# A change to a kernel

A Trainium2 kernel in raw Bass. Each change is traced through the code before it is run; then its result is given, and at the end why.

## The inputs

From the reference program:

~~~python
D_MODEL = 1024
BATCH = 1
SEQ = 512
DEPTH = 2
DEC_BATCH = 8
DEC_SEQ = 8
PAST_LEN = 256
PAGE_SIZE = 128
N_A = DEPTH // 2
N_B = DEPTH - N_A
CONV_W = 31
N_HEADS = 16
N_KV = 4
GROUP = N_HEADS // N_KV
HEAD_DIM = D_MODEL // N_HEADS
KV_W = N_KV * HEAD_DIM
Q_W = N_HEADS * HEAD_DIM
L_CMP = 32
STRIDE = 16
CMP_R = L_CMP // STRIDE
CMP_HID = 2 * HEAD_DIM
L_SEL = 64
TOP_N = 16
WINDOW = 512
Q_BLK = 128
D_FF = (8 * D_MODEL + 3 * 256 - 1) // (3 * 256) * 256
N_MOD = 6 * DEPTH + 4
EPS = 1e-6
FORCE = 1e3
NEG = -1e30
kernel_name = 'yoco_conformer_nsa_decoder_step'
~~~

The reference program's inputs, by name, type and shape:

~~~text
x_prompt: float32 [1, 512, 1024]
x_sample: float32 [8, 8, 1024]
cache_kv: float32 [20, 128, 4, 4, 64]
page_table: int32 [8, 2]
state_win: float32 [8, 256, 2, 4, 64]
state_conv: float32 [1, 8, 30, 1024]
c_prompt: float32 [1, 1024]
c_sample: float32 [8, 1024]
w_ada: float32 [1024, 16384]
b_ada: float32 [16384]
norm_g: float32 [2, 2, 1024]
conv_w_pw1: float32 [1, 1024, 2048]
conv_b_pw1: float32 [1, 2048]
conv_w_dw: float32 [1, 31, 1024]
conv_b_dw: float32 [1, 1024]
conv_ln_g: float32 [1, 1024]
conv_ln_b: float32 [1, 1024]
conv_w_pw2: float32 [1, 1024, 1024]
ffn_w_up: float32 [2, 1024, 5632]
ffn_w_down: float32 [2, 2816, 1024]
kv_norm_g: float32 [1024]
w_kv: float32 [1024, 1536]
w_cmp1: float32 [2, 32, 64, 128]
w_cmp2: float32 [2, 128, 64]
pe_cmp: float32 [2, 32, 64]
nsa_w_in: float32 [1, 1024, 1072]
nsa_w_o: float32 [1, 1024, 1024]
final_norm_g: float32 [1024]
~~~

## The kernel

This version passes the check below. Parts that the changes do not touch are left out, as marked.

~~~python
from contextlib import ExitStack
import concourse.bass as bass
from concourse import mybir
F32 = mybir.dt.float32
F32R = mybir.dt.float32r
I32 = mybir.dt.int32
ACT = mybir.ActivationFunctionType
ALU = mybir.AluOpType
AX = mybir.AxisListType
P = 128
D = 1024
DC = D // P
TP = 512
NB, NT = 8, 8
TS = NB * NT
T = TP + TS
HT = T // 2
CW = 31
# ... lines 19 to 21 left out
NH, NKV, G, HD = 16, 4, 4, 64
LC, ST = 32, 16
NCP = (TP - LC) // ST + 1
PAST = 256
NCS = (PAST + NT - LC) // ST + 1
PG = 128
NPG = PAST // PG
EPS = 1e-6
SCALE = HD ** -0.5
NKS = PAST + TS
FAR = 1e32
SLOPES = [2.0 ** (-8.0 * (h + 1) / NH) for h in range(NH)]
R_NG, R_B1, R_BDW, R_LNG, R_LNB, R_KVG, R_FING, R_PE, R_END = 0, 32, 48, 56, 64, 72, 80, 88, 120
NORMS = [(R_NG, 0, 1), (R_NG + 8, 3, 4), (R_KVG, 12, 13), (R_NG + 16, 6, 7), (R_NG + 24, 9, 10), (R_FING, 14, 15)]
STAT_OF = [0, 1, 2, 2, 3, 4]
GATES = [2, 5, 5, 8, 11, 11]
UNITS = []
for _j in range(DC):
    UNITS += [("pw1", 0, DC, _j * P, P), ("pw1", 0, DC, D + _j * P, P)]
# ... lines 41 to 46 stand in the diff
        for p in range(FHC):
            out += [(f"up{layer}", 0, DC, hf * FH + p * P, P), (f"up{layer}", 0, DC, FF + hf * FH + p * P, P)]
        out += [(f"down{layer}", hf * FH, FHC, m * P, P) for m in range(DC)]
    return out
# ... lines 51 to 55 left out
UNITS += [("in", 0, DC, _m * P, P) for _m in range(DC)] + [("in", 0, DC, D, 3 * NH)]
# ... lines 57 to 62 left out
STEPS = (CW + 3) // 4
RING = 3
LOOP_PAIRS = 3
LOOPS = FHC // LOOP_PAIRS
assert 2 * LOOP_PAIRS % RING == 0
STRIP = 512
N_STRIP = 16 * D // STRIP
# ... lines 70 to 77 stand in the diff
SMP_FRONT = [2, 6, 7, 9, 10, 11, 12, 13]
SMP_BACK = [3, 8, 8, 10, 12, 12, 14, 15]
def KVI(n):
    return PROMPTS[n]
# ... lines 82 to 140 left out
def build(nc, a, o, c):
    ctx = ExitStack()
    with ctx:
        sems = {}
        def S(name):
            if name not in sems:
                sems[name] = ctx.enter_context(nc.semaphore(name))
            return sems[name]
        base = [(nc.sbuf_base + 31) // 32 * 32]
        def at(name, shape, off, dt=F32):
            return nc.alloc_sbuf_tensor_at(name, shape, dt, offset=off)
        def place(name, shape, dt=F32):
# ... lines 153 to 166 left out
        sqb = at("sqb", [P, DC, T], rH)
# ... lines 168 to 173 left out
        u_s = at("u_s", [P, DC, CW - 1 + NT, NB], rF + DC * (CW - 1 + TP) * 4)
        y = at("y", [P, DC, T], rF + (DC * (CW - 1 + TP) + DC * NB * (CW - 1 + NT)) * 4)
        assert DC * (CW - 1 + TP) + DC * NB * (CW - 1 + NT) + DC * T <= 2 * FHC * T
        us4 = at("us4", [P, 4, (CW - 1 + NT) * NB], rF + (DC * (CW - 1 + TP) + DC * NB * (CW - 1 + NT) + DC * T) * 4)
        assert (DC * (CW - 1 + TP) + DC * NB * (CW - 1 + NT) + DC * T + 4 * NB * (CW - 1 + NT)) <= 2 * FHC * T
        rows0 = at("rows0", [P, 5, P], rF + DC * (CW - 1 + TP) * 4 + DC * NB * (CW - 1 + NT) * 4)
# ... lines 180 to 217 left out
        assert o3 + 1312 <= rA + RING_ADA * 4 * STRIP * 4
# ... lines 219 to 230 left out
        r = at("r", [P, T], rR2)
        oTs = at("oTs", [P, DC, TS], rR2)
        rMu = region(T * 4)
        mu = at("mu", [P, T], rMu)
# ... lines 235 to 240 stand in the diff
        stage = at("stage", [P, 2, D], rG)
        P2 = at("P2", [P, 8, 2 * NKV, TP // 16], rG)
        vc_s = at("vc_s", [NCS, NB, NKV, HD], rG)
        taps4 = at("taps4", [P, 2, 4, STEPS, 32], rG)
        ident = place("ident", [P, P])
        ones = place("ones", [P, P])
        vT = place("vT", [P, R_END])
        wdT = place("wdT", [P, CW * DC])
# ... lines 249 to 252 left out
        sel = place("sel", [P, 1 + NB])
        sel32 = place("sel32", [P, 32])
        wd4 = place("wd4", [P, 4, STEPS, DC])
        peb = place("peb", [P, 2])
        acoef = place("acoef", [P, DC, 1 + NB])
        epst = place("epst", [P, 1])
# ... lines 259 to 261 left out
        tmask = place("tmask", [P, NT])
# ... lines 263 to 270 left out
        assert base[0] <= nc.sbuf_usable_end, (base[0], nc.sbuf_usable_end)
        ps = ctx.enter_context(nc.psum_tensor("ps", [P, 8, 512], F32))
        def tile(u, w=P):
            s = 2 * (u % RING)
            return ps[0:w, s:s + 2, 0:HT]
# ... lines 276 to 282 stand in the diff
        stats0 = ps[:, 4:6, 0:HT]
        raw_in = [S(f"raw_in{i}") for i in range(RING)]
        hi_ready, lo_ready = S("hi_ready"), S("lo_ready")
        tile_done, tile_free = S("tile_done"), S("tile_free")
        ada_in = [S(f"ada_in{i}") for i in range(3)]
        ada_used, ada_row, ada_tr, ada_ev = S("ada_used"), S("ada_row"), S("ada_tr"), S("ada_ev")
# ... lines 289 to 294 left out
        def load_unit(sp, u, shift=0):
            name, r0, K, c0, w = UNITS[u]
            slot = u % RING
            src = W[name][r0:r0 + K * P, :].rearrange("(c p) n -> p c n", p=P)
            sp.dma_start(raw[:, slot, 0:K, 0:w], src[:, :, bass.ds(c0 + shift, w)]).then_inc(raw_in[slot], 16)
        def load_ada(sp, n):
            if n >= RING_ADA:
                sp.wait_ge(ada_used, n - RING_ADA + 1)
            c0, k0 = n // 2 * STRIP, n % 2 * 4
            sp.dma_start(ada[:, n % RING_ADA], wada[:, k0:k0 + 4, c0:c0 + STRIP]).then_inc(ada_in[n % RING_ADA], 16)
        SPLIT_AHEAD = 3
# ... lines 306 to 310 left out
        win_rows = a["state_win"].rearrange("b (q e) t h d -> b q e (t h d)", e=2)
# ... lines 312 to 314 left out
        wss = o["win_sample"].rearrange("b s t h d -> b s (t h d)")
        CMP_PLAN = {0: [], 1: [], 2: [("bias", 0), ("turn", 0), ("turn", 1)], 3: [("turn", 2), ("turn", 3)],
# ... lines 317 to 324 left out
                mine = [b for b in range(NB) if TURN[("s_oturn", b, 0)] % 2 == par]
                if mine:
                    turned(eng, ("s_oturn", mine[-1], 0))
        block = ctx.enter_context(nc.Block())
# ... lines 329 to 357 stand in the diff
                load_ada(sp, n_ada)
                n_ada += 1
            u_next = RING
            for u in range(U_PW2):
                sp.wait_ge(lo_ready, u_next - RING + 1)
                load_unit(sp, u_next)
                u_next += 1
                for _k in range(2 * STRIP_PLAN[u]):
# ... lines 366 to 371 stand in the diff
                    sp.wait_ge(lo_ready, u_next - RING + 1)
                    load_unit(sp, u_next)
                    u_next += 1
            for layer in range(2):
                if layer:
                    plain(U_WO)
                    for b in range(NB):
                        if b < 2:
                            sp.wait_ge(tile_done, U_WO)
                        elif b == 2:
                            sp.wait_ge(S("gs_dve"), 2)
                            sp.wait_ge(S("pt_pe"), TURN[("p_gates", 0, 0)] + 1)
                        else:
                            sp.wait_ge(S("s_pv"), b - 2)
                        for pg in range(NPG):
                            page = sp.value_load(pgt[0:1, b * NPG + pg:b * NPG + pg + 1], min_val=0,
                                                 max_val=a["cache_kv"].shape[0] - 1)
                            n = PG // 2
                            sp.dma_start(Cs[b % 3][pg * n:(pg + 1) * n],
                                         page_rows[bass.ds(page, 1), :, :, 512:1024].rearrange("n q e f -> (n q) e f"))\
                                .then_inc(S(f"s_in{b % 3}"), 16)
                        sp.dma_start(Cw[b % 3][:], win_rows[b]).then_inc(S(f"s_in{b % 3}"), 16)
                    sp.wait_ge(S("s_pv"), NB)
                    plain(U_WO + RING)
                for hf in range(2):
# ... lines 397 to 399 left out
                    with sp.Fori(0, LOOPS) as i:
                        for k in range(n):
                            sp.wait_ge(lo_ready, i * n + (u0 + k - RING + 1))
# ... lines 403 to 407 left out
        def _(pool):
            def load_rows(bk):
                if bk >= 5:
                    pool.wait_ge(S("xi_pe"), bk - 4)
# ... lines 412 to 417 left out
                pool.dma_start(rows_in(bk), src).then_inc(S(f"xi_in{ROW_BUF[bk]}"), 16)
            for bk in range(5):
                load_rows(bk)
            nc.gpsimd.memset(ones[:], 1.0).then_inc(S("const"), 1)
            nc.gpsimd.memset(epst[:], EPS).then_inc(S("const"), 1)
            nc.gpsimd.memset(cpad[:], 0.0).then_inc(S("const"), 1)
            nc.gpsimd.memset(u_p[:, :, 0:CW - 1], 0.0).then_inc(S("const"), 1)
            for bk in range(5, 7):
                load_rows(bk)
            pool.dma_start(pgt[:], a["page_table"].rearrange("b n -> (b n)").unsqueeze(0)).then_inc(S("pg_in"), 16)
            nc.gpsimd.memset(wd4[:], 0.0).then_inc(S("wd4"), 1)
            pool.wait_ge(S("xi_pe"), 7)
            pool.wait_ge(S("wd4"), 1)
            nc.gpsimd.memset(us4[96:P, :, (CW - 4 + NT) * NB:], 0.0).then_inc(S("wd4"), 1)
            pool.wait_ge(S("wd4"), 2)
            pool.wait_ge(S("vec_dve"), 4 + 16)
            for j in range(DC):
                if j >= 2:
# ... lines 436 to 453 stand in the diff
            pool.dma_start(distc[:], c["distc"]).then_inc(S("cb_in"), 16)
            pool.dma_start(maskc[:], c["maskc"]).then_inc(S("cb_in"), 16)
            pool.dma_start(tmask[:], c["tmask"]).then_inc(S("cb_in"), 16)
            pool.dma_start(tabc[:], c["tabc"]).then_inc(S("cb_in"), 16)
# ... lines 458 to 478 left out
            pool.wait_ge(S("st_ck"), sums_done(2))
            pool.dma_start(dist[:], c["dist"]).then_inc(S("dist_in"), 16)
            pool.wait_ge(S("hp_pe"), 3)
            pool.wait_ge(tile_free, U_KV + 10)
            for par in range(2):
                pool.dma_start(Ksw[64 * par:64 * par + 64], kvT[64 - 64 * par:128 - 64 * par, 0:4, 0:TP]).then_inc(S("ksw_in"), 16)
            for tb in range(5):
# ... lines 486 to 490 left out
                else:
                    pool.dma_start(kvs, stage[0:TS, 0, :]).then_inc(S("kv_out0"), 16)
                    pool.wait_ge(S("rt_ev"), 5 * tb + 5)
                    for b in range(NB):
                        pool.dma_start(wss[b, PAST:PAST + NT, :], winst[NT * b:NT * b + NT, 0, :]).then_inc(S("win_out"), 16)
# ... lines 496 to 522 left out
            pool.wait_ge(S("thru"), 32)
        @block.scalar
        def _(act):
            A = nc.scalar.activation
            def split_hi(u, ub=None):
# ... lines 528 to 537 left out
                    act.wait_ge(tile_done, i * n + (u - RING + 1))
                A(wh[:, u % RING, 0:K, 0:w], raw[:, u % RING, 0:K, 0:w], ACT.Copy).then_inc(hi_ready, 1)
            def strip_out(s_, turned):
                if s_ is not None:
# ... lines 542 to 548 stand in the diff
                        q = 4 * turned + k
                        A(mods[:, q, :], ps[:, 7, 16 * k:16 * k + 9], ACT.Identity, bias=badaT[:, q:q + 1]).then_inc(ada_ev, 1)
            def root(st):
                act.wait_ge(S("st_tb"), st)
                A(scrap[:], epst[:], ACT.Sqrt).then_inc(S("st_tb"), 1)
                act.wait_ge(S("st_ck"), sums_done(st))
                A(halves(r[:]), stats if st else stats0, ACT.Sqrt, scale=1.0 / D, bias=epst[:]).then_inc(S("st_rms"), 1)
            def square(st, m):
                act.wait_ge(x_upd, DC * {1: 0, 2: 2, 3: 3, 4: 5}[st] + m + 1)
                if m >= 2:
                    act.wait_ge(S("st_add"), 6 * (st - 1) + max(m - 2, 1))
                A(t2[:, m % 2, :], x[:, m, :], ACT.Square).then_inc(S("st_sq"), 1)
            def norm_hi(k):
                sh = NORMS[k][1]
                if k == 3:
                    act.wait_ge(tile_done, U_IN)
                if k < 5:
                    act.wait_ge(S("n_s"), 3 * k + 3)
                    A(Hh[:, :, TP:T], fs[:], ACT.Copy).then_inc(S("n_hi"), 1)
                for cc in range(DC):
                    act.wait_ge(S("n_t"), DC * k + cc + 1)
# ... lines 570 to 575 stand in the diff
            act.wait_ge(S("const"), 4)
            A(cpad[:, :, 0:1 + NB], ps[:, 6, 0:72].rearrange("p (b k) -> p k b", k=DC), ACT.Copy).then_inc(S("vec_act"), 1)
            def block_out(bk):
                act.wait_ge(S("xi_pe"), bk + 1)
                n = xi_rows[bk]
                src = ps[:, 2 * ROW_BANK[bk] + 1, 0:4 * n].rearrange("p (c t) -> p c t", c=4)
                if bk < 5:
                    dst = x[:, 4:8, bk * P:bk * P + n]
                else:
                    dst = u_s[:, 4:8, 0:CW - 1, 4 * (bk - 5):4 * (bk - 4)].rearrange("p c t b -> p c b t")
                    src = src.rearrange("p c (b t) -> p c b t", b=4)
                A(dst, src, ACT.Copy).then_inc(S("xi_act"), 1)
            def square0(c0, c1):
                for cc in range(c0, c1):
# ... lines 590 to 612 stand in the diff
                  ACT.Identity, bias=vT[:, R_BDW + j:R_BDW + j + 1]).then_inc(S("cs_ev"), 1)
            s_ = STRIPS_FIRST + 1
            for j in range(DC):
                for k in range(2):
                    u = 2 * j + k
                    if u == 1 or STRIP_PLAN[u] > 1:
                        strip_out(s_, s_ - 1)
                        s_ += 1
                    if k == 1:
                        act.wait_ge(tile_done, u + 1)
                        if j >= 2:
                            act.wait_ge(tile_free, 2 * (j - 1))
                        else:
                            act.wait_ge(S("n_lo"), 9)
                        A(halves(t2[:, j % 2, :]), tile(u), ACT.Sigmoid,
                          bias=vT[:, R_B1 + DC + j:R_B1 + DC + j + 1]).then_inc(S("sig"), 1)
                    split_hi(u + SPLIT_AHEAD)
                    if STRIP_PLAN[u]:
                        strip_out(s_, s_ - 1)
# ... lines 632 to 640 stand in the diff
            act.wait_ge(S("cr_ev"), 2)
# ... lines 642 to 660 stand in the diff
            def ffn(layer):
                act.wait_ge(S("n_lo"), 9 * (2 if layer == 0 else 5))
                for hf in range(2):
                    u0 = U_FFN[layer] + hf * F_UNITS
                    q0 = (2 * layer + hf) * FHC
                    for p in range(FHC):
# ... lines 667 to 669 left out
                        split_hi(ua + SPLIT_AHEAD)
                        if q >= 2:
                            act.wait_ge(S("ff_lo"), q - 1)
                        A(halves(t), tile(ua), ACT.Silu).then_inc(S("ff_silu"), 1)
                        split_hi(ua + 1 + SPLIT_AHEAD)
                        act.wait_ge(tile_free, ua + 2)
                        A(ah[:, p, :], t, ACT.Copy).then_inc(S("ff_hi"), 1)
                    for m in range(DC):
                        split_hi(u0 + 2 * FHC + m + SPLIT_AHEAD)
# ... lines 679 to 685 left out
            def cmp_turn(b):
# ... lines 687 to 689 left out
                A(CPv[:, :, b % 4].rearrange("p f h n -> p h n f"),
                  ps[:, 7, :].rearrange("p (h n f) -> p h n f", h=NKV, f=8), ACT.Copy).then_inc(S("cp_act"), 1)
            def cmp_hidden(g2):
                n = 4 * NKV * NCS
                for t in range(2):
# ... lines 695 to 698 left out
                    A(dst, ps[:, 6 + t, 0:n], ACT.Silu, bias=peb[:, t:t + 1]).then_inc(S("hc"), 1)
            def cmp_bias():
                act.wait_ge(S("hp_pe"), 1)
                A(peb[:], ps[:, 6, 0:2], ACT.Copy).then_inc(S("hc"), 1)
                act.wait_ge(S("hc"), 1)
            def cmp_prompt():
                for t in range(2):
                    act.wait_ge(S("hp_pe"), 2 + t)
                    A(t2[:, 0, P * t:P * t + G * NCP], ps[:, 6 + t, 0:G * NCP], ACT.Silu, bias=peb[:, t:t + 1]).then_inc(S("hc"), 1)
# ... lines 708 to 720 left out
            def rows_out(k):
# ... lines 722 to 727 left out
                if g3 == 0 and tb == 0:
                    act.wait_ge(S("cr_out"), 16 * (1 + NT))
                dst = stage[0:n, tb % 2, 512 * g3:512 * g3 + 512] if g3 < 2 else winst[0:n, tb % 2, :]
                A(dst, src, ACT.Copy).then_inc(S("rt_ev"), 1)
                if g3:
                    A(vrow[0:n, tb, g3 - 1].rearrange("p h d -> p (h d)"), src[:, 256:512], ACT.Copy).then_inc(S("rt_ev"), 1)
# ... lines 734 to 754 left out
            def evacuate(m):
# ... lines 756 to 759 left out
                if what == "turn":
                    if freed(m):
                        act.wait_ge(S("pv"), freed(m))
                    K = NCP if x_ == 0 else P
# ... lines 764 to 823 left out
            for tb in range(5):
# ... lines 825 to 828 left out
                A(stage[0:n, tb % 2, 512:1024], ps[0:n, 2 * (tb % 3) + 1, :], ACT.Copy).then_inc(S("fe_act"), 1)
        @block.vector
        def _(dve):
            V = nc.vector
            def split_lo(u):
                if u >= NU:
                    return
                K, w = UNITS[u][2], UNITS[u][4]
                dve.wait_ge(hi_ready, u + 1)
                V.tensor_tensor(wl[:, u % RING, 0:K, 0:w], raw[:, u % RING, 0:K, 0:w],
                                wh[:, u % RING, 0:K, 0:w].bitcast(F32), ALU.subtract).then_inc(lo_ready, 1)
            def norm(k):
                g0, sh, sc = NORMS[k]
# ... lines 842 to 846 left out
                dve.wait_ge(ada_ev, 2 * max(4 * (sh + 1), 4 * (sc + 1)))
                V.scalar_tensor_tensor(acoef[:], mods[:, sc * DC:(sc + 1) * DC, :], 1.0,
                                       vT[:, g0:g0 + DC].unsqueeze(2).to_broadcast([P, DC, 1 + NB]),
                                       ALU.add, ALU.mult).then_inc(S("n_a"), 1)
# ... lines 851 to 865 left out
                V.tensor_tensor(f4, f4, per_seq(mods[:, sh * DC:(sh + 1) * DC, 1:]), ALU.add).then_inc(S("n_s"), 1)
# ... lines 867 to 871 left out
                def low(cc):
                    dve.wait_ge(S("n_hi"), 9 * k + cc + 2)
                    V.scalar_tensor_tensor(Hl[:, cc, 0:TP], t2[:, cc % 2, 0:TP], mods[:, sh * DC + cc, 0:1],
                                           Hh[:, cc, 0:TP].bitcast(F32), ALU.add, ALU.subtract).then_inc(S("n_lo"), 1)
# ... lines 876 to 885 left out
            def add_square(st, m):
                if m in (0, DC - 1):
                    return
                dve.wait_ge(S("st_sq"), DC * st + m + 1)
                if m > 1:
                    dve.wait_ge(S("st_add"), 6 * (st - 1) + m - 1)
                V.tensor_tensor(mu[:], t2[:, 0, :] if m == 1 else mu[:], t2[:, m % 2, :], ALU.add).then_inc(S("st_add"), 1)
            def residual(rs, m, u):
# ... lines 894 to 897 left out
                V.tensor_tensor(rtmp[:, m % 2, :].rearrange("p (b t) -> p b t", b=NB),
                                t[:, 1, HT - TS:HT].rearrange("p (b t) -> p b t", b=NB),
                                mods[:, g, 1:].unsqueeze(2).to_broadcast([P, NB, NT]), ALU.mult).then_inc(S("r_s"), 1)
                V.scalar_tensor_tensor(x[:, m, 0:HT], t[:, 0, :], mods[:, g, 0:1], x[:, m, 0:HT],
                                       ALU.mult, ALU.add).then_inc(S("r_p"), 1)
                V.scalar_tensor_tensor(x[:, m, HT:TP], t[:, 1, 0:TP - HT], mods[:, g, 0:1], x[:, m, HT:TP],
                                       ALU.mult, ALU.add).then_inc(tile_free, 1)
                dve.wait_ge(S("r_s"), DC * rs + m + 1)
# ... lines 906 to 918 stand in the diff
                    for g in range(4):
# ... lines 920 to 925 stand in the diff
                if bk < 5:
                    dst = x[:, 0:4, bk * P:bk * P + n]
                else:
                    dst = u_s[:, 0:4, 0:CW - 1, 4 * (bk - 5):4 * (bk - 4)].rearrange("p c t b -> p c b t")
# ... lines 930 to 935 left out
            dve.wait_ge(S("const"), 4)
            taps = S("conv")
            odd_sum = r[:, 0:TP]
            for j in range(DC):
                ua = 2 * j
                split_lo(ua + SPLIT_AHEAD)
# ... lines 942 to 944 left out
                V.scalar_tensor_tensor(u_p[:, j, n0:n0 + HT], ta[:, 0, :], b1, sg[:, 0:HT], ALU.add, ALU.mult).then_inc(S("glu_p"), 1)
                V.scalar_tensor_tensor(u_p[:, j, n0 + HT:n0 + TP], ta[:, 1, 0:TP - HT], b1, sg[:, HT:TP],
                                       ALU.add, ALU.mult).then_inc(S("glu_p"), 1)
                V.scalar_tensor_tensor(u_s[:, j, n0:, :].rearrange("p t b -> p b t"), ta[:, 1, TP - HT:HT].rearrange("p (b t) -> p b t", b=NB), b1,
                                       sg[:, TP:T].rearrange("p (b t) -> p b t", b=NB), ALU.add, ALU.mult).then_inc(tile_free, 2)
# ... lines 950 to 953 left out
                V.tensor_scalar(acc[0], u_p[:, j, 0:TP], wj[0], vT[:, R_BDW + j:R_BDW + j + 1],
                                ALU.mult, ALU.add).then_inc(taps, 1)
# ... lines 956 to 961 left out
                V.scalar_tensor_tensor(acc[0], u_p[:, j, 2:2 + TP], wj[2], acc[0], ALU.mult, ALU.add).then_inc(taps, 1)
                per = 4
                with dve.Fori(0, (CW - 3) // per) as i:
                    for k in range(3, 3 + per):
                        dve.wait_ge(taps, i * per + (n0 + k - 1))
                        V.scalar_tensor_tensor(acc[k % 2], u_p[:, j, bass.ds(i * per + k, TP)],
                                               wdT[:, bass.ds(i * (per * DC) + (k * DC + j), 1)], acc[k % 2],
                                               ALU.mult, ALU.add).then_inc(taps, 1)
                dve.wait_ge(taps, n0 + CW)
                V.tensor_tensor(acc[0], acc[0], acc[1], ALU.add).then_inc(taps, 1)
            dve.wait_ge(S("ln_mu"), 1)
            dve.wait_ge(S("cs_ev"), DC)
            dve.wait_ge(taps, (CW + 1) * DC)
            for cc in range(DC):
                V.tensor_tensor(y[:, cc, :], y[:, cc, :], mu[:], ALU.subtract).then_inc(S("ln_yc"), 1)
            dve.wait_ge(S("ln_rms"), 1)
# ... lines 978 to 984 left out
            ln_t(0)
            ln_t(1)
            for cc in range(DC):
                if cc + 2 < DC:
# ... lines 989 to 994 stand in the diff
                add_square(1, m)
            def ffn(layer):
                for hf in range(2):
                    u0 = U_FFN[layer] + hf * F_UNITS
                    q0 = (2 * layer + hf) * FHC
                    for p in range(FHC):
                        q = q0 + p
                        split_lo(u0 + 2 * p + SPLIT_AHEAD)
                        dve.wait_ge(tile_done, u0 + 2 * p + 2)
                        dve.wait_ge(S("ff_silu"), q + 1)
                        t = halves(t2[:, q % 2, :])
                        V.tensor_tensor(t, tile(u0 + 2 * p + 1), t, ALU.mult).then_inc(tile_free, 2)
                        split_lo(u0 + 2 * p + 1 + SPLIT_AHEAD)
# ... lines 1008 to 1033 left out
            def cmp_pairs():
                dve.wait_ge(S("cr_out"), 16 * (1 + NT))
# ... lines 1036 to 1047 left out
            for f in range(12):
                u = U_KV + f
                dve.wait_ge(tile_done, u + 1)
                V.tensor_copy(halves(kvT[:, KV_SLOT[f], :]), tile(u)).then_inc(tile_free, 1)
                split_lo(u + SPLIT_AHEAD)
                if f == 9:
                    dve.wait_ge(tile_free, U_KV + 4)
# ... lines 1055 to 1063 left out
            dve.wait_ge(tile_free, U_IN)
            norm(3)
            for t in range(DC):
# ... lines 1067 to 1069 left out
                for par in range(2):
                    V.tensor_scalar(qs[64 * (kv % 2):64 * (kv % 2) + 64, kv // 2, :, 2 * (t % 2) + par, :],
                                    smp_cols(tile(u)[64 * par:64 * par + 64]), -SCALE, None,
                                    ALU.mult).then_inc(S("q_dve") if par == 0 else tile_free, 1)
# ... lines 1074 to 1080 left out
            def scores(n, a):
# ... lines 1082 to 1088 left out
                for par in range(2):
                    g = 2 * (a // 2) + par
                    s = 2 * g + a % 2
                    V.tensor_tensor_reduce(out=Pp[:, n % 2, s, 0:L], in0=ps[:, 2 * (k % 2) + par, 0:L], in1=dist[:, TP - L:TP],
                                           scale=SLOPES[G * kv + g], scalar=3.0e38, op0=ALU.add, op1=ALU.min,
# ... lines 1094 to 1125 left out
            def s_scores(b):
                k = SLOT[("s_score", b, 0)]
                bank, nm = 2 * (k % 2), nminS[:, b % 2, :]
# ... lines 1129 to 1134 left out
                V.tensor_tensor_reduce(out=Ps[:, b % 2, 0, :], in0=ps[:, bank, 0:NKS], in1=tabs[:, b, :],
                                       scale=1.0, scalar=3.0e38, op0=ALU.add, op1=ALU.min,
                                       accum_out=nm[:, 1:2]).then_inc(S("s_z"), 1)
                V.tensor_tensor(z, ps[:, bank, NKS:NKS + NCS], tabc[:], ALU.add).then_inc(S("s_z"), 1)
                V.tensor_tensor_reduce(out=Ps[:, b % 2, 1, :], in0=ps[:, bank + 1, 0:NKS], in1=tabs[:, b, :],
                                       scale=1.0, scalar=3.0e38, op0=ALU.add, op1=ALU.min,
# ... lines 1141 to 1153 left out
            def evacuate(m):
# ... lines 1155 to 1158 left out
                if what == "turn":
                    if freed(m):
                        dve.wait_ge(S("pv"), freed(m))
                    K = NCP if x_ == 0 else P
# ... lines 1163 to 1238 left out
        def _(pe):
            M = nc.tensor.matmul
            def tr(out, in_):
                return nc.tensor.transpose(out, in_, ident[0:in_.shape[0], 0:in_.shape[0]])
            def dense(u, hi, lo, ready=None, tiles=1, midway=None):
                K, w = UNITS[u][2], UNITS[u][4]
                pe.wait_ge(lo_ready, u + tiles)
                if u + tiles > RING:
                    pe.wait_ge(tile_free, u + tiles - RING)
# ... lines 1248 to 1260 left out
            def strip(s_):
                for hf in range(2):
                    n = 2 * s_ + hf
                    pe.wait_ge(ada_in[n % RING_ADA], 16 * (n // RING_ADA + 1))
                    if hf == 0 and s_:
                        pe.wait_ge(ada_row, s_)
                    for g in range(4):
                        last = M(ps[32 * g:32 * g + 32, 6, :], cpad[:, 4 * hf + g, :], ada[:, n % RING_ADA, g, :],
                                 start=(hf == 0), stop=(hf == 1))
                    last.then_inc(ada_used, 1)
            convs = 0
            def turn_strip(s_):
                pe.wait_ge(ada_row, s_ + 1)
                if convs:
                    pe.wait_ge(S("cs_ev"), convs)
# ... lines 1276 to 1282 stand in the diff
                    last = M(ps[:, bank + h, 0:HT], ones[:], src[:, h * HT:(h + 1) * HT], start=(cc == 0), stop=(cc == n - 1))
                last.then_inc(done, 1)
            def stat(st):
                pe.wait_ge(S("st_add"), 6 * st)
                sum_chunk(mu, 0, S("st_ck"), 2)
                pe.wait_ge(S("st_sq"), DC * (st + 1))
                sum_chunk(t2[:, (DC - 1) % 2, :], 1, S("st_ck"), 2)
# ... lines 1290 to 1295 left out
            tr(ps[:, 6, 0:72], rows0[0:72, 4, :]).then_inc(S("c_pe"), 1)
            def block_in(bk):
                n = xi_rows[bk]
                pe.wait_ge(S(f"xi_in{ROW_BUF[bk]}"), 16 * (1 + bk // 5))
                if ROW_BANK[bk] in ROW_BANK[:bk]:
                    before = max(k for k in range(bk) if ROW_BANK[k] == ROW_BANK[bk])
                    pe.wait_ge(S("xi_dve"), before + 1)
                    pe.wait_ge(S("xi_act"), before + 1)
                for cc in range(DC):
# ... lines 1305 to 1338 stand in the diff
            pe.wait_ge(S("xi_act"), 7)
            s_ = STRIPS_FIRST + 1
            def next_strip():
                nonlocal s_
                strip(s_)
                turn_strip(s_ - 1)
                s_ += 1
            def sample_conv(j):
                pe.wait_ge(S("taps_in"), j + 1)
                pe.wait_ge(S("us4_in"), 16 * 16 * (j + 1))
                for i in range(STEPS):
                    for g in range(4):
                        last = M(ps[32 * g:32 * g + 32, 7, TS:2 * TS], taps4[:, j % 2, g, i, :],
                                 us4[:, g, 4 * i * NB:(4 * i + NT) * NB], start=(i == 0), stop=(i == STEPS - 1))
                last.then_inc(S("cs_pe"), 1)
            dense(0, Hh, Hl, normed(0), tiles=RING, midway=next_strip)
            for u in range(U_PW2):
                if u >= RING:
                    dense(u, Hh, Hl, midway=next_strip if STRIP_PLAN[u] > 1 else None)
                if STRIP_PLAN[u]:
                    next_strip()
                if u in CONV_AT:
# ... lines 1361 to 1372 stand in the diff
            for cc in range(DC):
# ... lines 1374 to 1387 stand in the diff
            def updated(u0, K, hi, lo, st, ready, tiles):
                dense(u0, hi, lo, ready, tiles=tiles)
                for m in range(DC):
                    if m >= tiles:
                        dense(u0 + m, hi, lo)
                if st is not None:
                    stat(st)
            updated(U_PW2, DC, Hh, Hl, 1, ln_ready, RING)
# ... lines 1396 to 1439 left out
            def cmp_keys(g2):
                n = 4 * NKV * NCS
                pe.wait_ge(S("hc"), 2 + 2 * g2)
                M(ps[0:HD, 6, 0:n], w2t[:, 0, :], t2[:, 1, 0:n], start=True, stop=True).then_inc(S("kc_pe"), 1)
# ... lines 1444 to 1453 left out
            def cmp_prompt_out():
                pe.wait_ge(S("hc"), 7)
                M(ps[0:HD, 6, 0:G * NCP], w2t[:, 0, :], t2[:, 0, 0:G * NCP], start=True, stop=True).then_inc(S("kc_pe"), 1)
# ... lines 1457 to 1520 left out
            def turn(m):
# ... lines 1522 to 1527 left out
                bank = free_turn(m)
                K = P if br < 2 else NCP
# ... lines 1530 to 1533 left out
            def product(n, x_):
# ... lines 1535 to 1542 left out
                K = P if br < 2 else NCP
# ... lines 1544 to 1548 left out
            def s_keys(m):
                _w, b, br = m
                bank = free_turn(m)
# ... lines 1552 to 1558 left out
            def s_scores(b):
                k = SLOT[("s_score", b, 0)]
                bank = 2 * (k % 2)
# ... lines 1562 to 1580 left out
            def s_turn(m):
# ... lines 1582 to 1585 left out
                bank = free_turn(m)
                for kb in range(3):
                    K = P if kb < 2 else TS
# ... lines 1589 to 1612 left out
            def s_out_turn(m):
                b = m[1]
                pe.wait_ge(S("o_free"), ORD[("sample", b)] + 1)
                bank = free_turn(m)
# ... lines 1617 to 1621 left out
            for m in ATT:
# ... lines 1623 to 1641 left out
                elif what == "s_gates":
                    bank = free_turn(m)
# ... lines 1644 to 1648 left out
                elif what == "p_gates":
                    bank = free_turn(m)
# ... lines 1651 to 1653 left out
                elif what == "vc":
                    bank = free_turn(m)
# ... lines 1656 to 1687 left out
def shape_constants():
# ... lines 1689 to 1710 left out
    sel = np.zeros((P, 1 + NB))
# ... lines 1712 to 1729 left out
    for name, shape in _OUTS:
# ... lines 1731 to 1734 left out
~~~

## The check

Each version is built for the chip and then run in the instruction-level simulator with its race detector on. The run must end, and the outputs must be finite and agree with the reference within bounds. A version can fail by a data race, a semaphore race, a deadlock, NaN or inf, wrong values, a read of memory that it has not written, or a refusal by the build. The simulator fills memory that was never written with NaN and refuses most reads of bytes that still belong to an earlier tile.

## Change 1, to the kernel above

~~~diff
--- before.py
+++ after.py
@@ -41,6 +41,7 @@
 U_PW2 = len(UNITS)
 UNITS += [("pw2", 0, DC, _m * P, P) for _m in range(DC)]
 CONV_AT = {2 * j + 5: j for j in range(DC - 2)}
+ROWS_AT = {2 * j + 3: j for j in range(DC - 1)}
 def _ffn_units(layer):
     out = []
     for hf in range(2):
@@ -70,8 +71,10 @@
 STRIPS_FIRST = 4
 ROW_BUF = [0, 1, 2, 3, 4, 0, 1]
 ROW_BANK = [0, 1, 2, 0, 1, 0, 1]
-STRIP_PLAN = [0, 0, 1] + [2] * 12 + [1]
-assert len(STRIP_PLAN) == U_PW2 and sum(STRIP_PLAN) + 2 == N_STRIP - STRIPS_FIRST
+STRIP_PLAN = [0, 0, 1] + [1, 1, 2, 1] * 3 + [1]
+STRIPS_TAIL, STRIPS_LN = 6, 3
+assert len(STRIP_PLAN) == U_PW2
+assert STRIPS_FIRST + 2 + sum(STRIP_PLAN) + STRIPS_TAIL + STRIPS_LN == N_STRIP
 RING_ADA = 3
 PROMPTS = [(0, 1), (0, 3), (1, 3), (1, 1), (2, 1), (0, 2), (2, 3), (0, 0),
            (3, 3), (1, 0), (1, 2), (2, 0), (2, 2), (3, 1), (3, 2), (3, 0)]
@@ -235,6 +238,7 @@
         dist = at("dist", [P, TP], rMu)
         adarow = at("adarow", [P, STRIP], rMu)
         rS = region(DC * TS * 4)
+        ada_rows = (adarow, at("adarow2", [P, STRIP], rS))
         fs = at("fs", [P, DC, TS], rS)
         qs = at("qs", [P, 2, NB, G, NT], rS)
         rG = region(2 * D * 4)
@@ -276,7 +280,9 @@
         def halves(ap):
             return ap.rearrange("p (b t) -> p b t", b=2)
         def sums_done(st):
-            return DC + 2 * st
+            return 1 + 2 * st
+        def row_of(s_):
+            return ada_rows[s_ >= STRIPS_FIRST + 2]
         def smp_cols(t_):
             return t_[:, 1, HT - TS:HT].rearrange("p (b t) -> p b t", b=NB)
         stats = ps[:, 6:8, 0:HT]
@@ -329,29 +335,11 @@
         @block.sync
         def _(sp):
             sp.dma_start(ident[:], c["ident"]).then_inc(S("id_in"), 16)
-            sp.dma_start(rows0[0:8, 4, :], a["c_prompt"].rearrange("b (k p) -> (b k) p", p=P)).then_inc(S("c_in"), 16)
-            sp.dma_start(rows0[8:72, 4, :], a["c_sample"].rearrange("b (k p) -> (b k) p", p=P)).then_inc(S("c_in"), 16)
             sp.dma_start(sel[:], c["sel"]).then_inc(S("id_in"), 16)
             n_ada = 0
             while n_ada < RING_ADA:
                 load_ada(sp, n_ada)
                 n_ada += 1
-            vrows = rows0[0:R_END, 0, :]
-            at_row = 0
-            for name, n in (("norm_g", 32), ("conv_b_pw1", 16), ("conv_b_dw", 8), ("conv_ln_g", 8),
-                            ("conv_ln_b", 8), ("kv_norm_g", 8), ("final_norm_g", 8), ("pe_cmp", 32)):
-                flat = a[name]
-                dims = "abcd"[:len(flat.shape)]
-                if len(dims) > 1:
-                    flat = flat.rearrange(f"{' '.join(dims)} -> ({' '.join(dims)})")
-                sp.dma_start(vrows[at_row:at_row + n, :], flat.rearrange("(r p) -> r p", p=P)).then_inc(S("vec_in"), 16)
-                at_row += n
-            wd = a["conv_w_dw"].rearrange("a w (c p) -> (a w c) p", p=P)
-            for i in range(2):
-                sp.dma_start(rows0[0:124, 1 + i, :], wd[124 * i:124 * i + 124, :]).then_inc(S("vec_in"), 16)
-            sp.dma_start(rows0[:, 3, :], a["b_ada"].rearrange("(r p) -> r p", p=P)).then_inc(S("vec_in"), 16)
-            load_ada(sp, n_ada)
-            n_ada += 1
             for u in range(RING):
                 load_unit(sp, u)
             while n_ada < 2 * (STRIPS_FIRST + 2) + RING_ADA:
@@ -366,6 +354,9 @@
                     if n_ada < 2 * N_STRIP:
                         load_ada(sp, n_ada)
                         n_ada += 1
+            while n_ada < 2 * N_STRIP:
+                load_ada(sp, n_ada)
+                n_ada += 1
             def plain(to):
                 nonlocal u_next
                 while u_next < to:
@@ -436,18 +427,11 @@
                     pool.wait_ge(S("cs_pe"), j - 1)
                 nc.gpsimd.tensor_tensor(taps4[:, j % 2], sel32[:].unsqueeze(1).unsqueeze(1).to_broadcast([P, 4, STEPS, 32]),
                                         wd4[:, :, :, j:j + 1].to_broadcast([P, 4, STEPS, 32]), ALU.mult).then_inc(S("taps_in"), 1)
-                pool.wait_ge(tile_free, 2 * (j + 1))
-                if j:
-                    pool.wait_ge(S("cs_pe"), j)
-                for g in range(4):
-                    for sh in range(4):
-                        n = (CW - 1 + NT - sh) * NB
-                        pool.dma_start(us4[32 * sh:32 * sh + 32, g, 0:n],
-                                       u_s[32 * g:32 * g + 32, j, sh:, :].rearrange("p t b -> p (t b)")).then_inc(S("us4_in"), 16)
-            pool.wait_ge(ada_used, 2 * N_STRIP)
-            pool.dma_start(o["conv_sample"][0, :, 0:CW - 1 - NT, :],
-                           a["state_conv"][0, :, NT:CW - 1, :]).then_inc(S("thru"), 16)
-            pool.dma_start(wss[:, 0:PAST, :], a["state_win"].rearrange("b s t h d -> b s (t h d)")).then_inc(S("thru"), 16)
+                if j == 0:
+                    pool.wait_ge(ada_used, 2 * STRIPS_FIRST + 4)
+                    pool.dma_start(o["conv_sample"][0, :, 0:CW - 1 - NT, :],
+                                   a["state_conv"][0, :, NT:CW - 1, :]).then_inc(S("thru"), 16)
+                    pool.dma_start(wss[:, 0:PAST, :], a["state_win"].rearrange("b s t h d -> b s (t h d)")).then_inc(S("thru"), 16)
             pool.wait_ge(tile_done, U_PW2 + 1)
             pool.wait_ge(ada_ev, 16 * DC)
             pool.dma_start(w2t[:], a["w_cmp2"].rearrange("t e d -> e t d")).then_inc(S("cb_in"), 16)
@@ -542,7 +526,7 @@
                     act.wait_ge(ada_used, 2 * s_ + 2)
                     if s_:
                         act.wait_ge(ada_tr, s_)
-                    A(adarow[:], ps[:, 6, :], ACT.Copy).then_inc(ada_row, 1)
+                    A(row_of(s_)[:], ps[:, 6, :], ACT.Copy).then_inc(ada_row, 1)
                 if turned is not None:
                     act.wait_ge(ada_tr, turned + 1)
                     for k in range(4):
@@ -570,6 +554,22 @@
                     dst = Hh if k < 5 else xf
                     A(dst[:, cc, 0:TP], t2[:, cc % 2, 0:TP], ACT.Identity,
                       bias=mods[:, sh * DC + cc, 0:1]).then_inc(S("n_hi"), 1)
+            act.dma_start(rows0[0:8, 4, :], a["c_prompt"].rearrange("b (k p) -> (b k) p", p=P)).then_inc(S("c_in"), 16)
+            act.dma_start(rows0[8:72, 4, :], a["c_sample"].rearrange("b (k p) -> (b k) p", p=P)).then_inc(S("c_in"), 16)
+            vrows = rows0[0:R_END, 0, :]
+            at_row = 0
+            for name, n in (("norm_g", 32), ("conv_b_pw1", 16), ("conv_b_dw", 8), ("conv_ln_g", 8),
+                            ("conv_ln_b", 8), ("kv_norm_g", 8), ("final_norm_g", 8), ("pe_cmp", 32)):
+                flat = a[name]
+                dims = "abcd"[:len(flat.shape)]
+                if len(dims) > 1:
+                    flat = flat.rearrange(f"{' '.join(dims)} -> ({' '.join(dims)})")
+                act.dma_start(vrows[at_row:at_row + n, :], flat.rearrange("(r p) -> r p", p=P)).then_inc(S("vec_in"), 16)
+                at_row += n
+            wd = a["conv_w_dw"].rearrange("a w (c p) -> (a w c) p", p=P)
+            for i in range(2):
+                act.dma_start(rows0[0:124, 1 + i, :], wd[124 * i:124 * i + 124, :]).then_inc(S("vec_in"), 16)
+            act.dma_start(rows0[:, 3, :], a["b_ada"].rearrange("(r p) -> r p", p=P)).then_inc(S("vec_in"), 16)
             act.wait_ge(S("c_in"), 32)
             A(rows0[0:72, 4, :], rows0[0:72, 4, :], ACT.Silu).then_inc(S("c_silu"), 1)
             act.wait_ge(S("c_pe"), 1)
@@ -590,23 +590,33 @@
                     A(sqb[:, cc, :], x[:, cc, :], ACT.Square).then_inc(S("st_sq"), 1)
             for bk in range(5):
                 block_out(bk)
-            strip_out(0, None)
             act.wait_ge(S("xi_dve"), 5)
             act.wait_ge(S("xi_act"), 5)
+            square0(0, DC)
+            strip_out(0, None)
+            block_out(5)
             act.wait_ge(S("vec_dve"), 3)
-            square0(0, 3)
             strip_out(1, 0)
-            square0(3, 8)
             for u in range(SPLIT_AHEAD):
                 split_hi(u)
-            strip_out(2, 1)
-            block_out(5)
             block_out(6)
             root(0)
+            strip_out(2, 1)
             strip_out(3, 2)
             strip_out(None, STRIPS_FIRST - 1)
+            norm_hi(0)
             strip_out(STRIPS_FIRST, None)
-            norm_hi(0)
+            def sample_rows(j):
+                if j == 0:
+                    act.wait_ge(S("wd4"), 2)
+                act.wait_ge(tile_free, 2 * (j + 1))
+                if j:
+                    act.wait_ge(S("cs_pe"), j)
+                for g in range(4):
+                    for sh in range(4):
+                        n = (CW - 1 + NT - sh) * NB
+                        A(us4[32 * sh:32 * sh + 32, g, 0:n], u_s[32 * g:32 * g + 32, j, sh:, :].rearrange("p t b -> p (t b)"),
+                          ACT.Copy).then_inc(S("us4_in"), 1)
             def sample_out(j):
                 act.wait_ge(S("cs_pe"), j + 1)
                 A(y[:, j, TP:T].rearrange("p (b t) -> p t b", b=NB), ps[:, 7, TS:2 * TS].rearrange("p (t b) -> p t b", b=NB),
@@ -632,9 +642,14 @@
                         s_ += 1
                     if u in CONV_AT:
                         sample_out(CONV_AT[u])
-            strip_out(None, N_STRIP - 1)
-            sample_out(DC - 2)
-            sample_out(DC - 1)
+                    if u in ROWS_AT:
+                        sample_rows(ROWS_AT[u])
+            for k in range(STRIPS_TAIL):
+                strip_out(s_, s_ - 1)
+                s_ += 1
+                if k == 1:
+                    sample_out(DC - 2)
+            sample_rows(DC - 1)
             act.wait_ge(S("cr_pe"), 1)
             A(stage[0:CW - 1, 0, :].rearrange("p (b f) -> p b f", b=2), ps[0:CW - 1, 0:2, :], ACT.Copy).then_inc(S("cr_ev"), 1)
             A(stage[0:TS, 1, :].rearrange("p (b f) -> p b f", b=2), ps[0:TS, 2:4, :], ACT.Copy).then_inc(S("cr_ev"), 1)
@@ -642,19 +657,28 @@
             act.dma_start(o["conv_prompt"][0, 0], stage[0:CW - 1, 0, :]).then_inc(S("cr_out"), 16)
             for t in range(NT):
                 act.dma_start(o["conv_sample"][0, :, CW - 1 - NT + t, :], stage[NB * t:NB * t + NB, 1, :]).then_inc(S("cr_out"), 16)
+            sample_out(DC - 1)
             act.wait_ge(S("ln_pe"), DC)
-            A(halves(mu[:]), stats, ACT.Copy, scale=1.0 / D).then_inc(S("ln_mu"), 1)
+            A(halves(mu[:]), stats0, ACT.Copy, scale=1.0 / D).then_inc(S("ln_mu"), 1)
             for cc in range(DC):
                 act.wait_ge(S("ln_yc"), cc + 1)
                 A(sqb[:, cc, :], y[:, cc, :], ACT.Square).then_inc(S("ln_sq"), 1)
+                if cc == 1:
+                    strip_out(s_, s_ - 1)
+                    s_ += 1
             act.wait_ge(S("ln_pe"), 2 * DC)
-            A(halves(r[:]), stats, ACT.Sqrt, scale=1.0 / D, bias=epst[:]).then_inc(S("ln_rms"), 1)
+            A(halves(r[:]), stats0, ACT.Sqrt, scale=1.0 / D, bias=epst[:]).then_inc(S("ln_rms"), 1)
+            while s_ < N_STRIP:
+                strip_out(s_, s_ - 1)
+                s_ += 1
             for cc in range(DC):
                 act.wait_ge(S("ln_t"), cc + 1)
                 A(y[:, cc, :], t2[:, cc % 2, :], ACT.Silu, scale=vT[:, R_LNG + cc:R_LNG + cc + 1],
                   bias=vT[:, R_LNB + cc:R_LNB + cc + 1]).then_inc(S("ln_s"), 1)
                 act.wait_ge(S("ln_s"), cc + 1)
                 A(Hh[:, cc, :], y[:, cc, :], ACT.Copy).then_inc(S("ln_hi"), 1)
+                if cc == 1:
+                    strip_out(None, N_STRIP - 1)
             for m in range(DC):
                 split_hi(U_PW2 + m + SPLIT_AHEAD)
                 square(1, m)
@@ -906,13 +930,17 @@
                 V.tensor_tensor(x[:, m, TP:T], x[:, m, TP:T], rtmp[:, m % 2, :], ALU.add).then_inc(x_upd, 1)
             for bk in range(7):
                 if bk == 5:
+                    dve.wait_ge(S("st_sq"), 1)
+                    for cc in range(1, DC):
+                        dve.wait_ge(S("st_sq"), cc + 1)
+                        if cc > 1:
+                            dve.wait_ge(S("st_a0"), cc - 1)
+                        V.tensor_tensor(sqb[:, 0, :], sqb[:, 0, :], sqb[:, cc, :], ALU.add).then_inc(S("st_a0"), 1)
                     dve.wait_ge(S("vec_pe"), 1)
                     V.tensor_copy(vT[:], ps[:, 7, 0:R_END]).then_inc(S("vec_dve"), 1)
                     V.tensor_copy(wdT[:], ps[:, 7, R_END:R_END + 248]).then_inc(S("vec_dve"), 1)
                     V.tensor_copy(badaT[:], ps[:, 7, 384:512]).then_inc(S("vec_dve"), 1)
                     V.tensor_reduce(sel32[:], ident[:].rearrange("p (g c) -> p c g", c=32), AX.X, ALU.add).then_inc(S("vec_dve"), 1)
-                    for u in range(SPLIT_AHEAD):
-                        split_lo(u)
                     dve.wait_ge(S("wd4"), 1)
                     dve.wait_ge(S("vec_dve"), 2)
                     wd_k = wdT[:].rearrange("p (k c) -> p k c", c=DC)
@@ -920,6 +948,9 @@
                         for sh in range(4):
                             V.tensor_copy(wd4[32 * sh:32 * sh + 32, g, 0:(CW - sh + 3) // 4, :],
                                           wd_k[32 * g:32 * g + 32, sh:CW:4, :]).then_inc(S("vec_dve"), 1)
+                if bk == 6:
+                    for u in range(SPLIT_AHEAD):
+                        split_lo(u)
                 dve.wait_ge(S("xi_pe"), bk + 1)
                 n = xi_rows[bk]
                 src = ps[:, 2 * ROW_BANK[bk], 0:4 * n].rearrange("p (c t) -> p c t", c=4)
@@ -989,6 +1020,7 @@
                     ln_t(cc + 2)
                 dve.wait_ge(S("ln_hi"), cc + 1)
                 V.tensor_tensor(Hl[:, cc, :], y[:, cc, :], Hh[:, cc, :].bitcast(F32), ALU.subtract).then_inc(S("ln_lo"), 1)
+            dve.wait_ge(ada_ev, 4 * N_STRIP)
             for m in range(DC):
                 residual(0, m, U_PW2 + m)
                 split_lo(U_PW2 + m + SPLIT_AHEAD)
@@ -1276,7 +1308,7 @@
                 if s_:
                     pe.wait_ge(ada_ev, 4 * s_)
                 for k in range(4):
-                    last = M(ps[:, 7, 16 * k:16 * k + 9], adarow[:, P * k:P * k + P], sel[:], start=True, stop=True)
+                    last = M(ps[:, 7, 16 * k:16 * k + 9], row_of(s_)[:, P * k:P * k + P], sel[:], start=True, stop=True)
                 last.then_inc(ada_tr, 1)
             def sum_chunk(src, cc, done, n=DC, bank=6):
                 for h in range(2):
@@ -1305,34 +1337,29 @@
                     last = tr(ps[:, 2 * ROW_BANK[bk] + cc // 4, (cc % 4) * n:(cc % 4 + 1) * n],
                               rows_in(bk)[:, cc * P:(cc + 1) * P])
                 last.then_inc(S("xi_pe"), 1)
-            def sums0(c0, c1):
-                for cc in range(c0, c1):
-                    pe.wait_ge(S("st_sq"), cc + 1)
-                    sum_chunk(sqb[:, cc, :], cc, S("st_ck"), bank=4)
             for bk in range(5):
                 block_in(bk)
-            pe.wait_ge(S("const"), 4)
-            pe.wait_ge(S("vec_act"), 1)
-            strip(0)
             pe.wait_ge(S("vec_in"), 16 * 11)
             tr(ps[:, 7, 0:R_END], rows0[0:R_END, 0, :])
             tr(ps[:, 7, R_END:R_END + 124], rows0[0:124, 1, :])
             tr(ps[:, 7, R_END + 124:R_END + 248], rows0[0:124, 2, :])
             tr(ps[:, 7, 384:512], rows0[:, 3, :]).then_inc(S("vec_pe"), 1)
+            pe.wait_ge(S("const"), 4)
+            pe.wait_ge(S("vec_act"), 1)
+            strip(0)
+            block_in(5)
             pe.wait_ge(S("vec_dve"), 3)
+            strip(1)
+            turn_strip(0)
             pe.wait_ge(S("xi_dve"), 3)
             pe.wait_ge(S("xi_act"), 3)
-            strip(1)
-            turn_strip(0)
-            sums0(0, 3)
-            strip(2)
-            turn_strip(1)
-            sums0(3, 8)
-            block_in(5)
+            pe.wait_ge(S("st_a0"), DC - 1)
+            sum_chunk(sqb[:, 0, :], 0, S("st_ck"), 1, bank=4)
             block_in(6)
-            strip(3)
-            turn_strip(2)
-            turn_strip(3)
+            for s_ in range(2, STRIPS_FIRST):
+                strip(s_)
+                turn_strip(s_ - 1)
+            turn_strip(STRIPS_FIRST - 1)
             strip(STRIPS_FIRST)
             pe.wait_ge(S("st_rms"), 1)
             pe.wait_ge(S("xi_dve"), 7)
@@ -1361,12 +1388,12 @@
                     pe.wait_ge(ada_ev, 4 * (s_ - 1))
                     sample_conv(CONV_AT[u])
                     convs += 1
-            turn_strip(N_STRIP - 1)
-            pe.wait_ge(ada_ev, 4 * N_STRIP)
-            for j in range(DC - 2, DC):
-                if j == DC - 1:
-                    pe.wait_ge(S("cs_ev"), DC - 1)
-                sample_conv(j)
+            for k in range(STRIPS_TAIL):
+                next_strip()
+                if k == 1:
+                    pe.wait_ge(ada_ev, 4 * (s_ - 1))
+                    sample_conv(DC - 2)
+                    convs += 1
             pe.wait_ge(tile_free, U_PW2)
             for cc in range(DC):
                 tr(ps[0:CW - 1, cc // 4, (cc % 4) * P:(cc % 4 + 1) * P], u_p[:, cc, TP:TP + CW - 1])
@@ -1374,14 +1401,21 @@
                 last = tr(ps[0:TS, 2 + cc // 4, (cc % 4) * P:(cc % 4 + 1) * P],
                           u_s[:, cc, CW - 1:, :].rearrange("p t b -> p (t b)"))
             last.then_inc(S("cr_pe"), 1)
+            pe.wait_ge(ada_ev, 4 * (s_ - 1))
+            sample_conv(DC - 1)
+            convs += 1
             pe.wait_ge(S("cs_ev"), DC)
             for cc in range(DC):
                 pe.wait_ge(S("conv"), (CW + 1) * (cc + 1))
-                sum_chunk(y[:, cc, :], cc, S("ln_pe"))
+                sum_chunk(y[:, cc, :], cc, S("ln_pe"), bank=4)
+            next_strip()
             pe.wait_ge(S("ln_mu"), 1)
             for cc in range(DC):
                 pe.wait_ge(S("ln_sq"), cc + 1)
-                sum_chunk(sqb[:, cc, :], cc, S("ln_pe"))
+                sum_chunk(sqb[:, cc, :], cc, S("ln_pe"), bank=4)
+            while s_ < N_STRIP:
+                next_strip()
+            turn_strip(N_STRIP - 1)
             def ln_ready(cc):
                 pe.wait_ge(S("ln_lo"), cc + 1)
             pe.wait_ge(S("cr_ev"), 2)
~~~

### Trace

1. Hunks, in order.
- `ROWS_AT` is added, mapping u=3,5,..,15 to j=0..6.
- `STRIP_PLAN` is thinned; `STRIPS_TAIL`, `STRIPS_LN` and asserts are added.
- `adarow2` is placed on region `rS`, the region of `fs` and `qs`.
- `sums_done` becomes 1+2*st; `row_of` selects a row buffer.
- sync: the small row loads leave, and the remaining `load_ada` calls follow the loop.
- gpsimd: the sixteen `us4` DMAs per j and their waits go; the pass-through DMAs move to j==0.
- scalar: it takes the row loads, reorders its start, and gains `sample_rows` (writes `us4`, increments `us4_in` by 1). It gets tail strips, `stats0` for the layer norm, and strips inside the layer norm.
- vector: it folds `sqb` into chunk 0 (`st_a0`), moves `split_lo`, and waits on `ada_ev` before the residual.
- tensor: `row_of`, a reordered start, a single `sum_chunk`, tail strips, and layer-norm sums in bank 4.

2. Strip count. `STRIP_PLAN` has 3+12+1=16 entries and sums to 1+15+1=17. Then 4+2+17+6+3=32, and `N_STRIP` is 16*1024/512=32. Both asserts hold.

3. `adarow2` takes 512*4=2048 bytes, and `rS` is 8*64*4=2048, so it fits. Does it overwrite live `fs`? `row_of(s_)` picks it from s_=6. Scalar writes strip 5 at u=1, then waits `n_lo` 9 in the k==1, j==0 branch, and reaches strip 6 only at u=2. The `fs` reader `A(Hh[:, :, TP:T], fs[:]...)` is earlier on scalar itself. The vector's own `fs` reads are in unprinted lines, but the `n_lo` count of 9 per norm fits eight chunks plus the sample columns. No fault shows.

4. Scalar row loads. The DMAs into `rows0` keep `c_in` at 2*16=32 and `vec_in` at (8+2+1)*16=176=16*11. The full counts are waited on by `act.wait_ge(S("c_in"), 32)` and `pe.wait_ge(S("vec_in"), 16 * 11)`. Bytes and names match.

5. Start order: can it stall? Scalar evacuates blocks 0..4 and then runs `square0(0, DC)`. Vector at bk==5 waits `st_sq` up to 8 and makes seven `st_a0` increments, each add waiting on the previous one. PE does blocks 0..4, the vector transposes (`vec_pe`), `strip(0)` and `block_in(5)`. The last needs `xi_dve` and `xi_act` at 4, both reached.
   Then `vec_dve` 3 follows once vector has folded and copied bank 7, so `turn_strip(0)` writes bank 7 after those reads. `sum_chunk(..., 1, bank=4)` presumably spans one chunk and gives `st_ck`=1=`sums_done(0)`. Its banks 4 and 5 were last used by block 2, closed by `xi_dve` 3 and `xi_act` 3. `block_in(6)` needs the `before`=4 evacuation, count 5, which is reached.

6. Strips 2 and 3. Scalar does `root(0)`, `strip_out(2, 1)`, `strip_out(3, 2)` and `strip_out(None, 3)`, so `ada_ev` is 16. Vector's norm(0) needs 2*max(4,8)=16, so `norm_hi(0)` can proceed, and then `strip_out(4, None)`. PE's `strip(4)` needs `ada_row` 4, available from strip 3; `strip(5)` in the first `dense` needs 5. This runs through to the projection loop.

7. gpsimd. At j==0 it waits `ada_used` 12, met when strips 0..5 are done. That strip is the midway of `dense(0)`, so no cycle forms. For j=2 it waits `cs_pe` 1, which depends on `sample_conv(0)`.

8. `sample_rows` operands. Input and output start at 32*g and 32*sh, all multiples of 32, in SBUF, with 32 partitions each. The Trainium skill lists a plain copy among ScalarE operations, and states partitions come from dim 0, which holds for this pattern. The edge memset is covered by `act.wait_ge(S("wd4"), 2)`. For j=0 at u=3, `tile_free` 2 comes from pair 0, which is already possible.

9. Does the consumer's count still fit? Each call makes 4*4=16 copies with `.then_inc(S("us4_in"), 1)`. After j=0 the semaphore is 16; after j=3 it is 64; after j=7 it is 128. The removed DMAs incremented 16 each: 256 per j, 2048 in total.
   The consumer stands outside every hunk: `pe.wait_ge(S("us4_in"), 16 * 16 * (j + 1))`. For j=0 it needs 256. The most that the new producer can ever supply is 128. The only printed increments of this semaphore were the removed DMAs and are now these copies.

10. First reach. PE calls `sample_conv(CONV_AT[u])` at u=5 with j=0. Scalar has put in 16 from u=3. It goes on at u=5: `sample_out(0)` comes before `sample_rows(1)` and waits `cs_pe` 1, which only `sample_conv(0)` increments. Scalar therefore stops at 16, PE at 256, gpsimd at `cs_pe` for j=2, and vector and sync behind them. The stop holds under every schedule.

11. Later places, briefly. The layer-norm sums in bank 4, the `cr_pe` evacuation, `mu` against `adarow` on `rMu`, and the tail strips all come after that wait, so they cannot be met first. `dve.wait_ge(ada_ev, 4 * N_STRIP)` equals 128, matching 32 strips of 4.

12. Weighing. The start sequence shows no fault before u=5, and build-time counts and space hold. The certain fault is the `us4_in` threshold still scaled for DMA increments of 16 while the new copies add 1. The forecast is a deadlock at the first `sample_conv`.

Verdict before the run: it deadlocks (chance of passing: 2 in 100).

### Result

The version deadlocked.

~~~text
DeadlockException: Deadlock detected!
simulate(): machine quiescent with 55 timeline(s) still parked — deadlock:
  core 0 I-1008: parked on SemWait { wait: SyncWait { sync_type: semaphore, id: 134, ant_name: Some("cs_pe"), wait_mode: sem_ge_imm, wait_value: Some(1), wait_reg: None }, receive_overhead_ns: 35 }
  core 0 I-1828: parked on SemWait { wait: SyncWait { sync_type: semaphore, id: 134, ant_name: Some("cs_pe"), wait_mode: sem_ge_imm, wait_value: Some(1), wait_reg: None }, receive_overhead_ns: 8 }
  core 0 I-213: parked on SemWait { wait: SyncWait { sync_type: semaphore, id: 110, ant_name: Some("ada_used"), wait_mode: sem_ge_imm, wait_value: Some(23), wait_reg: None }, receive_overhead_ns: 0 }
  core 0 I-4206: parked on SemWait { wait: SyncWait { sync_type: semaphore, id: 103, ant_name: Some("hi_ready"), wait_mode: sem_ge_imm, wait_value: Some(10), wait_reg: None }, receive_overhead_ns: 7 }
[cut]
~~~

## Trying a fix

Steps 9 and 10 found it: both timelines parked on `cs_pe` 1 follow from `us4_in` reaching 16 while `sample_conv(0)` waits 256. Separately, `stage` shares `rG` with `taps4`, and scalar now writes `stage` after `cr_pe` without waiting for `sample_conv(DC - 1)`; both orders need mending.

~~~diff
--- before.py
+++ after.py
@@ -652,4 +652,5 @@
             sample_rows(DC - 1)
             act.wait_ge(S("cr_pe"), 1)
+            act.wait_ge(S("cs_pe"), DC)
             A(stage[0:CW - 1, 0, :].rearrange("p (b f) -> p b f", b=2), ps[0:CW - 1, 0:2, :], ACT.Copy).then_inc(S("cr_ev"), 1)
             A(stage[0:TS, 1, :].rearrange("p (b f) -> p b f", b=2), ps[0:TS, 2:4, :], ACT.Copy).then_inc(S("cr_ev"), 1)
@@ -1373,5 +1374,5 @@
             def sample_conv(j):
                 pe.wait_ge(S("taps_in"), j + 1)
-                pe.wait_ge(S("us4_in"), 16 * 16 * (j + 1))
+                pe.wait_ge(S("us4_in"), 16 * (j + 1))
                 for i in range(STEPS):
                     for g in range(4):
~~~

Sixteen copies per chunk now meet thresholds 16 to 128. The wait for `cs_pe` 8 holds the `stage` writes until the last convolution has read `taps4`. It adds no cycle, because that convolution needs only `sample_rows(DC - 1)` and strip evacuations, all earlier on scalar. The remaining risk is a fault in the tail strips or layer norm, which the stop at u=5 hid; their printed counts and banks agree. Chance of passing: 84 in 100.

The patched version passed the check.

The run confirms that the thresholds 16 to 128 are reached; it does not test the `cs_pe` wait alone, and the patched version was not run on a chip. Both edits cure rather than quiet. The wait gives up an overlap of the `stage` copies with the last convolution. The forecast's "needs only `sample_rows(DC - 1)` and strip evacuations" is false: it also needs `taps_in` 8 from gpsimd and, before it on PE, `tile_free` 16; neither waits for the `stage` copies.

## Why change 1 failed

The rule comes from the code: a threshold above the sum of all the increments that can precede it never passes. Before the change each DMA's increment of 16 made 256 right.

The second fault was read from the code and shown by no run. `stage` and `taps4` both start at `rG` and take 8192 bytes per partition, so `stage[0:TS, 1, :]` covers `taps4[0:TS, 1]`, part of the half that j=7 uses. A buffer may be rewritten only after its last reader, and `cr_pe` signals transposes that now come before `sample_conv(DC - 1)`. Before the change they came after it, so `cr_pe` covered the last read as well.

A chip would stall on the same arithmetic (not run); the Trainium skill lists unsatisfiable semaphore waits among kernel hang causes.

The trace in hindsight. The forecast was right. Step 9 decided it by counting, and step 10 found the first reach. One slip: step 5 says "each add waiting on the previous one"; with `if cc > 1` the first of the seven adds waits on no `st_a0`, so six do. It does not affect the finding. Step 3 leaned on left-out lines for the vector's `fs` reads. Step 5's "presumably" was needless: the body of `sum_chunk` is printed, partly in the diff, and increments `done` once per call. Step 11 left the tail places unexamined, and so missed that the `cr_pe` evacuation writes over `taps4`. The patched version keeps the start order, `adarow2` and the bank 4 sums, so the pass clears those doubts for the simulator only.

To carry over. When a change alters the size or the number of a semaphore's increments, as here from 16 to 1 with the move from DMA to a compute engine, recompute every wait on that semaphore, including consumers that no hunk touches. When a reader moves behind a signal, check every buffer that the signal used to protect.
